# A change to a kernel

A Trainium2 kernel in raw Bass. Each change is traced through the code before it is run; then its result is given, and at the end why.

## The inputs

From the reference program:

~~~python
D_MODEL = 1024
BATCH = 1
SEQ = 256
DEPTH = 1
DEC_BATCH = 1
DEC_SEQ = 1024
PAST_LEN = 512
GRID_W = 64
D_A = D_MODEL
A_GROUPS = 4
A_CHUNK = 128
D_B = D_MODEL
POOL_WINDOWS = (2, 4, 8, 16)
B_GROUPS = len(POOL_WINDOWS)
B_GW = D_B // B_GROUPS
RET_HEADS = 4
RET_DV = D_MODEL // RET_HEADS
RET_DK = RET_DV // 2
RET_CHUNK = 128
PEER_HEADS = 8
PEER_NKEYS = 128
PEER_EXPERTS = PEER_NKEYS * PEER_NKEYS
PEER_DKEY = 256
PEER_TOPK = 16
PEER_BLOCK = 128
N_BRANCH = 3
EPS = 1e-6
IN_SPLITS = (D_A, D_A, D_B, RET_HEADS * RET_DK, RET_HEADS * RET_DK, RET_HEADS * RET_DV,
             RET_HEADS * RET_DV, RET_HEADS * RET_DV, N_BRANCH * D_MODEL)
IN_COLS = sum(IN_SPLITS)
IN_OFFSETS = tuple(int(o) for o in np.cumsum(IN_SPLITS)[:-1])
kernel_name = 'hybrid_gmlp_pool_retention_peer_flow_step'
_drawn_inputs = setup_inputs
def setup_inputs(seed: int = 0) -> dict:
    key = jax.random.key(seed)
    ks = jax.random.split(key, 21)
    f32 = jnp.float32
    nrm = lambda k, shape, s: jax.random.normal(k, shape, f32) * s
    base_logit = jnp.log(2.0 ** (5.0 + jnp.arange(RET_HEADS, dtype=f32)) - 1.0)
    return {
        'x_prompt': nrm(ks[0], (BATCH, SEQ, D_MODEL), 1.0),
        'x_sample': nrm(ks[1], (DEC_BATCH, DEC_SEQ, D_MODEL), 1.0),
        'state_ret': nrm(ks[2], (DEC_BATCH, DEPTH, 2, RET_HEADS, RET_DK, RET_DV), 1.0),
        'c': nrm(ks[3], (DEC_BATCH, D_MODEL), 1.0),
        'c_ctx': nrm(ks[4], (D_MODEL,), 1.0),
        'w_mod': nrm(ks[5], (DEPTH, D_MODEL, 6 * D_MODEL), 0.5 * D_MODEL ** -0.5),
        'b_mod': nrm(ks[6], (DEPTH, 6 * D_MODEL), 0.01),
        'norm_g': 1.0 + nrm(ks[7], (DEPTH, 2, D_MODEL), 0.02),
        'w_in': nrm(ks[8], (DEPTH, D_MODEL, IN_COLS), D_MODEL ** -0.5),
        'w_out': nrm(ks[9], (DEPTH, D_MODEL, D_MODEL), D_MODEL ** -0.5),
        'gmlp_ws': nrm(ks[10], (DEPTH, A_GROUPS, A_CHUNK, A_CHUNK), 0.5 * A_CHUNK ** -0.5),
        'gmlp_b': 1.0 + nrm(ks[11], (DEPTH, A_GROUPS, A_CHUNK), 0.02),
        'gmlp_ln_g': 1.0 + nrm(ks[12], (DEPTH, D_A), 0.02),
        'pool_w': nrm(ks[13], (DEPTH, B_GROUPS, B_GW, B_GW), B_GW ** -0.5),
        'pool_scale': 1.0 + nrm(ks[14], (DEPTH, D_B), 0.02),
        'ret_decay': base_logit[None, None, :] + nrm(ks[15], (DEPTH, 2, RET_HEADS), 0.1),
        'peer_wq': nrm(ks[16], (DEPTH, D_MODEL, PEER_HEADS * PEER_DKEY), D_MODEL ** -0.5),
        'peer_subkeys': nrm(ks[17], (DEPTH, PEER_HEADS, 2, PEER_NKEYS, PEER_DKEY // 2), (PEER_DKEY // 2) ** -0.5),
        'peer_u': nrm(ks[18], (DEPTH, PEER_EXPERTS, D_MODEL), D_MODEL ** -0.5),
        'peer_v': nrm(ks[19], (DEPTH, PEER_EXPERTS, D_MODEL), 0.5),
        'final_norm_g': 1.0 + nrm(ks[20], (D_MODEL,), 0.02),
    }
def setup_inputs(seed=0):
    import zlib
    import numpy as np
    out = dict(_drawn_inputs(seed))
    spreads = {}
    factors = {'gmlp_b': 200.0,
     'gmlp_ln_g': 200.0,
     'pool_scale': 140.678,
     'final_norm_g': 26.975,
     'state_ret': 23.272,
     'peer_wq': 5.366,
     'peer_subkeys': 5.408,
     'peer_u': 6.06,
     'peer_v': 5.387}
    for name, (base, spread) in spreads.items():
        noise = np.random.default_rng([zlib.crc32(name.encode()), seed]).standard_normal(out[name].shape)
        drawn = base * np.exp(spread * noise) if base else spread * noise
        out[name] = __import__('jax').numpy.asarray(drawn.astype(out[name].dtype))
    for name, factor in factors.items():
        out[name] = (out[name] * factor).astype(out[name].dtype)
    return out
~~~

## The kernel

This version passes the check below. Parts that the changes do not touch are left out, as marked.

~~~python
from contextlib import ExitStack
from dataclasses import dataclass
import numpy as np
import concourse.bass as bass
from concourse import mybir
ALU = mybir.AluOpType
ACT = mybir.ActivationFunctionType
AX = mybir.AxisListType
F32 = mybir.dt.float32
U32 = mybir.dt.uint32
P = 128
D = 1024
KD = D // P
CTX = 256
LAT = 1024
T = CTX + LAT
NC = T // P
CC = CTX // P
# ... lines 19 to 22 left out
GW = D // G
HEADS = 4
DK = 128
DV = 256
PH = 8
NK = 128
TOP = 16
UW = 512
# ... lines 31 to 36 stand in the diff
LHS = 8
KEEP = 6
ROWS = P
NR = NC * ROWS
ACT_LAG, PE_LAG = 1, 3
# ... lines 42 to 51 stand in the diff
    return ((at[:, None] >= at[None, :] - a) & (at[:, None] <= at[None, :] + b)).astype(np.float64)
def pool_constants():
# ... lines 54 to 68 left out
    first, last = half * rows // 2 - a, (half + 1) * rows // 2 - 1 + b
# ... lines 70 to 77 left out
    pair, g, qq = rr // 32, rr // 16 % 2, rr % 16
# ... lines 79 to 87 left out
class Event:
# ... lines 89 to 102 left out
    y: int = -1
    e: int = -1
# ... lines 105 to 116 stand in the diff
    def add(self, kind, n=0, unit=None, unit_tiles=None, pe=0.0, act=0.0, dve=0.0, **kw):
        ev = Event(kind, n=n, t=self.tiles if n else -1, cost=(pe, act, dve), **kw)
        if unit is not None:
            if not self.units or self.units[-1] != unit:
                self.units.append(unit)
                ev.first = True
            ev.u = len(self.units) - 1
            self.last[ev.u] = self.tiles + (unit_tiles or n) - 1
        self.tiles += n
        self.front.append(ev)
        return ev
    def norm(self, ev):
        ev.q, self.norms = self.norms, self.norms + 1
    def square(self, ev):
        ev.s, self.squares = self.squares, self.squares + 1
    def gate(self, ev):
        ev.x, self.gates = self.gates, self.gates + 1
    def silu(self, ev):
        ev.y, self.silus = self.silus, self.silus + 1
    def takes(self, ev, what):
        ev.e = len(self.ins)
        self.ins.append(what)
    def hs(self, p):
        ev = self.add("hs", i=p, act=2.6, dve=2.6)
        self.norm(ev)
        self.square(ev)
    def ht(self, p):
# ... lines 144 to 149 stand in the diff
        segs = max(1, nch // 4)
        for h in range(HEADS):
# ... lines 152 to 163 stand in the diff
                self.at["kt", G_, h, it] = ev.t
                self.at["sc", G_, h, it] = ev.t + 1
            def second(it):
                ev = self.add("sB", 2, g=G_, h=h, i=it, z=self.states, pe=2.8, act=1.4, dve=1.0)
                self.states += 1
                self.at["o", G_, h, it] = ev.t
# ... lines 170 to 184 stand in the diff
            for i in range(nch):
# ... lines 186 to 192 stand in the diff
                for b in range(2 if G_ else 1):
# ... lines 194 to 196 left out
                    if n and b == 0:
# ... lines 198 to 203 stand in the diff
        self.pools += n
        self.at["pw", G_, step] = ev.t + n - 1
    def group(self, k):
        cs = GROUPS[k]
# ... lines 208 to 213 left out
        ev = self.add("ln1", g=k, dve=.5)
# ... lines 215 to 264 left out
        def h2c(i):
# ... lines 266 to 268 left out
        for i in range(n + 2):
            if i < n:
                h2a(i)
            if 1 <= i <= n:
# ... lines 273 to 317 stand in the diff
        for e, n in enumerate(takes):
            k = self.front[n].g
# ... lines 320 to 323 left out
    def merge(self):
# ... lines 325 to 327 left out
        for k, cs in enumerate(GROUPS):
# ... lines 329 to 335 left out
        self.loaded, self.tail, self.x_at, self.gt_at, row = set(), [], 0, 0, 0
        for n, ev in enumerate(self.front):
            self.events.append(ev)
            self.spare(row, n + 1)
# ... lines 340 to 348 stand in the diff
            self.events.append(ev)
# ... lines 350 to 377 left out
        self.eng, self.sem, self.n = eng, sem, 0
    def step(self, ins):
        self.n += 1
        return ins.then_inc(self.sem, 1)
# ... lines 382 to 384 left out
    def link(self, ins):
        self.step(ins)
        self.settle()
def build(nc, a):
    plan = Plan()
    units, last, at, ins = plan.units, plan.last, plan.at, plan.ins
    with ExitStack() as ctx:
        def sb(name, shape, dt=F32):
            return ctx.enter_context(nc.sbuf_tensor(name, shape, dt))
        def sem(name):
            return ctx.enter_context(nc.semaphore(name))
        slots = sb("slots", [P, SLOTS, 2 * D])
        ring = sb("ring", [P, 2, KD * UW])
        arena = sb("arena", [P, 14848])
        def view(at0, n, text=None, **kw):
            v = arena[:, at0:at0 + n]
            return v.rearrange(text, **kw) if text else v
        def unit(u):
            return ring[:, u % 2, :].rearrange("p (k n) -> p k n", k=KD)
        width = [len(cs) * P for cs in STAGES]
# ... lines 405 to 412 stand in the diff
        zb = [view(0, 4 * w, "p (c d) -> p c d", d=UW) for w in width]
        S = view(12 * D, D, "p (r b d) -> p r b d", r=2, b=2)
        m8h = view(13 * D, UW)
        pw = view(13 * D + UW, D, "p (g b n) -> p g b n", g=2, b=2)
        A = view(0, 3 * D, "p (c d) -> p c d", c=3)
# ... lines 418 to 424 left out
        qp = view(10 * D, 2 * UW, "p (b n) -> p b n", b=2)
        qpT = view(11 * D, 2 * UW, "p (b n) -> p b n", b=2)
# ... lines 427 to 433 stand in the diff
        qd = tmp[:, 2, :].rearrange("p (b r n) -> p b r n", b=2, r=2)
# ... lines 435 to 439 left out
        fold = sb("fold", [P, HALF])
# ... lines 441 to 448 left out
        dots = sb("dots", [P, LHS])
# ... lines 450 to 456 stand in the diff
        s1 = sb("s1", [P, KD, 2])
        pk = sb("pk", [P, 2, 4, KD])
# ... lines 459 to 475 left out
        tv = sb("tv", [P, 2, TOP])
        ti = sb("ti", [P, 2, TOP], U32)
        tf = sb("tf", [P, 2, TOP])
        rest = sb("rest", [P, NK])
# ... lines 480 to 493 left out
        def bank(t):
            return ps[:, 2 + t % BANKS, :]
        hTd = nc.dram_tensor("hT_scratch", [NC, P, KD, P], F32, kind="Internal").ap()
# ... lines 497 to 500 left out
        m8d = nc.dram_tensor("mask_scratch", [HEADS, P, UW], F32, kind="Internal").ap()
        modd = nc.dram_tensor("mod_scratch", [8, D], F32, kind="Internal").ap()
# ... lines 503 to 509 stand in the diff
        full = [sem(f"full_{b}") for b in range(BANKS)]
        freed = [sem(f"freed_{b}") for b in range(BANKS)]
        unit_in = [sem(f"unit_in_{b}") for b in range(2)]
        x_in = [sem(f"x_in_{b}") for b in range(5)]
        x1_out = [sem(f"x1_out_{c}") for c in range(NC)]
        h2_out = [sem(f"h2_out_{c}") for c in range(NC)]
        o_out = [sem(f"o_out_{b}") for b in range(INS)]
        pool_out = [sem(f"pool_out_{b}") for b in range(2)]
        in_in = [sem(f"in_in_{b}") for b in range(INS)]
        h2R_in = [sem(f"h2R_in_{b}") for b in range(2)]
        row_in = [sem(f"row_in_{b}") for b in range(SLOTS)]
        acc_free = [s["acc0_free"], s["acc1_free"]]
        def filled(eng, t):
            eng.wait_ge(full[t % BANKS], t // BANKS + 1)
        def emptied(eng, t):
            eng.wait_ge(freed[t % BANKS], t // BANKS + 1)
# ... lines 526 to 529 left out
        def before(G_, ctx_count, lat_count):
# ... lines 531 to 536 stand in the diff
        def _(sp):
            def load_unit(u):
# ... lines 539 to 541 left out
                dst, done = ring[:, u % 2, :], unit_in[u % 2]
                if what == "late":
                    for b in range(2):
                        sp.dma_start(dst[:, b * 2 * D:(b + 1) * 2 * D], a["wlate"][2 * n + b]).then_inc(done, 16)
# ... lines 546 to 553 left out
                else:
                    src = {"wmod": ("wmod", n), "head": ("whead", 2 * n), "head2": ("whead", 2 * n + 1),
                           "wz": ("wz", n), "wa": ("wa", n), "wgb": ("wgb", n), "wout": ("wout", n)}
                    name, row = src[what] if what != "mlat" else ("mlat", 2 * n + units[u][2])
                    sp.dma_start(dst, a[name][row]).then_inc(done, 16)
            def load_x(p):
# ... lines 560 to 595 stand in the diff
                    for r in range(2):
# ... lines 597 to 603 left out
                elif k == "z" and ev.i == 0:
                    if ev.j == 0:
# ... lines 606 to 612 stand in the diff
                    sp.dma_start(pw.rearrange("p g b n -> p (g b n)"), a["poolw"][:, ev.j * D:(ev.j + 1) * D]
                                 ).then_inc(s["pw_in"], 16)
                elif k == "pw":
                    for n in range(ev.n):
                        b = (ev.y + n) % 2
                        emptied(sp, ev.t + n)
                        for c2 in range(2):
                            c = c2 if ev.g == 0 else CC + 4 * ev.j + 2 * n + c2
                            sp.dma_start(yd[c][:, ev.i * GW:(ev.i + 1) * GW], inb[:, b, c2 * GW:(c2 + 1) * GW]
                                         ).then_inc(pool_out[b], 16)
# ... lines 623 to 630 stand in the diff
                            sp.wait_ge(x1_out[c], 16)
                        sp.wait_ge(s["h2_done"], BASE[g])
                    for i, c in enumerate(cs):
                        sp.dma_start(hTg(g)[:, :, i * P:(i + 1) * P], hTd[c]).then_inc(s["hg_in"], 16)
                elif k == "gln":
# ... lines 636 to 642 stand in the diff
                            sp.wait_ge(h2_out[c], 16)
                        filled(sp, at["h2c", GROUPS[g - 1][-1]])
# ... lines 645 to 647 left out
                elif k == "ln1":
                    g = ev.g
                    if g < 2:
# ... lines 651 to 657 stand in the diff
                elif k == "gmod":
                    sp.wait_ge(s["modd_out"], 16)
                    filled(sp, at["tr", ev.g])
                    for v in range(3):
                        row = 4 * of_latents(GROUPS[ev.g][0]) + v
                        sp.dma_start(gmod[:, v, :], modd[row:row + 1, :].to_broadcast([P, D])
                                     ).then_inc(s["gm_in"], 16)
# ... lines 665 to 682 left out
            sp.wait_ge(s["y_out"], 16 * NC)
        @block.gpsimd
        def _(pool):
            st = Steps(pool, s["pool_step"])
# ... lines 687 to 692 stand in the diff
            st.step(g.iota(relb, [[-1, P]], base=0, channel_multiplier=1,
# ... lines 694 to 705 left out
            st.step(g.affine_select(out=ident[:, :], in_=ident[:, :], compare_op=ALU.not_equal, fill=1.0,
                                    base=0, pattern=[[-1, P]], channel_multiplier=1))
            st.link(g.affine_select(out=fold[:, :], in_=fold[:, :], compare_op=ALU.not_equal, fill=1.0,
# ... lines 709 to 714 stand in the diff
            pool.sem_inc(s["pool_consts"], 1)
            pool.wait_ge(s["exps_done"], 1)
            for h in range(HEADS):
                st.step(g.affine_select(out=m8[:, h, 0:P], in_=m8[:, h, 0:P], compare_op=ALU.is_ge,
                                        fill=0.0, base=0, pattern=[[1, P]], channel_multiplier=-1))
                st.step(g.affine_select(out=m8[:, h, P:2 * P], in_=m8[:, h, P:2 * P], compare_op=ALU.is_ge,
                                        fill=0.0, base=0, pattern=[[-1, P]], channel_multiplier=1))
            st.settle()
            pool.sem_inc(s["mask_done"], 1)
            for R in range(NR):
# ... lines 725 to 738 stand in the diff
            A_ = nc.scalar.activation
            for dst, name in ((cond[:, :], "cond"), (bmod[:, :], "bmod"), (ng[:, :], "ng"),
                              (decay[:, :], "decay"), (bsp[:, :], "bsp"), (mix[:, :], "mix"),
# ... lines 742 to 748 stand in the diff
            A_(lg[:, 3, :], lg[:, 2, :], ACT.Ln).then_inc(s["lg_ln"], 1)
            eng.wait_ge(s["lg_done"], 1)
            eng.wait_ge(s["pool_consts"], 1)
# ... lines 752 to 782 left out
            for ev in plan.events:
# ... lines 784 to 818 left out
                elif k == "hs":
# ... lines 820 to 823 left out
                    A_(junk, xin[ev.i][:, 1, :], ACT.Square, accum_out=sqs[:, ev.s % 4, 1:2]
                       ).then_inc(s["sq_done"], 1)
# ... lines 826 to 832 stand in the diff
                    for b in range(2):
                        kk = 2 * ev.j + b
# ... lines 835 to 843 stand in the diff
                    if ev.h:
                        eng.wait_ge(s["sm_done"], scans_by(ev.g, ev.h))
                    dst = (qT if k == "hq" else kT)[ev.g]
                    A_(dst[:, ev.j * w:(ev.j + 1) * w], bank(t)[:, 0:w], ACT.Copy,
                       scale=1.0 if k == "hq" else float(DK ** -0.5)).then_inc(freed[t % BANKS], 1)
                elif k == "hv":
                    filled(eng, t)
                    A_(vv[ev.g][:, 2 * ev.j:2 * ev.j + 2, :], bank(t).rearrange("p (c d) -> p c d", c=2),
                       ACT.Copy).then_inc(freed[t % BANKS], 1)
# ... lines 853 to 932 left out
                elif k == "h2c":
                    for b in range(2):
                        filled(eng, t + b)
                        A_(h2T[:, ev.i, 4 * b:4 * b + 4, :], bank(t + b).rearrange("p (k n) -> p k n", k=4),
                           ACT.Copy).then_inc(freed[(t + b) % BANKS], 1)
                elif k == "wq":
                    m, pairs = ev.i, 4 * len(GROUPS[ev.g])
                    if m < pairs:
                        filled(eng, t)
                        A_(qp[:, m % 2, :], bank(t), ACT.Copy).then_inc(freed[t % BANKS], 1)
                    if 1 <= m <= pairs:
# ... lines 944 to 949 stand in the diff
                    exps(ev.z)
        @block.tensor
        def _(pe):
            mm, transpose = nc.tensor.matmul, nc.tensor.transpose
            def room(t):
                if t >= BANKS:
                    pe.wait_ge(freed[t % BANKS], t // BANKS)
            def group(out, pairs):
                for n, (lhsT, rhs) in enumerate(pairs):
                    done = mm(out, lhsT, rhs, start=n == 0, stop=n == len(pairs) - 1)
                return done
            def row(R):
                p, g2, _, _, _ = row_of(R)
                n = R % ROWS
                start, stop = n == 16 * g2, n == 96 + 16 * g2 + 15
                pe.wait_ge(s["w_done"], R + 1)
                if start and p:
# ... lines 967 to 973 stand in the diff
            for ev in plan.events:
                k, t = ev.kind, ev.t
# ... lines 976 to 979 left out
                if ev.first:
                    pe.wait_ge(unit_in[ev.u % 2], unit_count(ev.u))
# ... lines 982 to 998 stand in the diff
                    pe.wait_ge(s["pk_done"], 1)
                    transpose(bank(t)[0:HALF, 0:P], pk.rearrange("p j v b -> p (j v b)"),
                              ident[:, :]).then_inc(full[t % BANKS], 1)
                elif k == "ht":
                    room(t)
                    pe.wait_ge(s["x_done"], 5)
                    for n in range(4):
                        kk, c = 2 * ev.j + n // 2, n % 2
                        done = transpose(bank(t)[:, n * P:(n + 1) * P],
                                         xin[ev.i][:, c, kk * P:(kk + 1) * P], ident[:, :])
                    done.then_inc(full[t % BANKS], 1)
# ... lines 1010 to 1019 stand in the diff
                elif k == "hv":
                    room(t)
# ... lines 1022 to 1026 left out
                    done.then_inc(full[t % BANKS], 1)
# ... lines 1028 to 1086 left out
                elif k == "pw":
# ... lines 1088 to 1090 left out
                    for n in range(ev.n):
                        room(t + n)
                        for c2 in range(2):
                            pairs = []
                            for b in range(2):
# ... lines 1096 to 1099 left out
                                pairs.append((src, pw[:, ev.i % 2, b, :]))
                            done = group(bank(t + n)[:, c2 * GW:(c2 + 1) * GW], pairs)
# ... lines 1102 to 1109 stand in the diff
                    room(t)
                    w2 = ring[:, ev.u % 2, :].rearrange("p (m k n) -> p m k n", m=2, k=KD)
# ... lines 1112 to 1115 left out
                    done.then_inc(full[t % BANKS], 1)
# ... lines 1117 to 1181 left out
        def _(dve):
# ... lines 1183 to 1200 left out
            def mod_columns(t, first_block):
                filled(dve, t)
                v.tensor_tensor(mod[:, first_block:first_block + 4, :],
                                bank(t)[:, 0:8].rearrange("p (b j) -> p b j", b=4),
                                bmod[:, first_block:first_block + 4].unsqueeze(2).to_broadcast([P, 4, 2]),
                                ALU.add).then_inc(freed[t % BANKS], 1)
# ... lines 1207 to 1210 left out
            def inverse_roots(q, n):
                dve.wait_ge(s["std_done"], q + 1)
                st.link(v.reciprocal(rsts[:, q % 4, 0:n], stds[:, q % 4, 0:n]))
# ... lines 1214 to 1223 stand in the diff
            def top16(values, spare, out_v, out_i):
                st.link(v.max(out_v[:, 0:8], values))
                st.step(v.max_index(out_i[:, 0:8], out_v[:, 0:8], values))
                st.link(v.match_replace(spare, out_v[:, 0:8], values, LOWEST))
# ... lines 1228 to 1238 stand in the diff
                st.step(v.tensor_copy(tf[:, :, :], ti[:, :, :]))
# ... lines 1240 to 1243 left out
                v.tensor_scalar(nmax[:, b, hd:hd + 1], best[:, 0:1], -1.0, None, ALU.mult
                                ).then_inc(s["top_done"], 1)
            def experts(ev):
# ... lines 1247 to 1259 left out
                for g2 in range(2):
                    for i in range(2):
                        here = picked[g2 * HALF:(g2 + 1) * HALF, :, :].rearrange("p v (q i) -> p v i q", i=2)
                        done = v.scalar_tensor_tensor(
# ... lines 1264 to 1281 left out
            for ev in plan.events:
# ... lines 1283 to 1312 left out
                elif k == "hs":
# ... lines 1314 to 1316 left out
                    for c in range(2):
# ... lines 1318 to 1333 stand in the diff
                        st.step(v.tensor_scalar(pk[:, j, 0, :], mod[:, 16:24, j], 0.5, None, ALU.mult))
# ... lines 1335 to 1431 left out
                elif k == "mix":
                    dve.wait_ge(s["tmp_free"], at["ga", ev.g, 1, ev.i] + 1)
                    for j in range(2):
                        filled(dve, t + j)
                        for b in range(2):
                            g2 = 2 * j + b
                            dst = A[:, ev.i, g2 * GW:(g2 + 1) * GW]
                            done = v.scalar_tensor_tensor(out=dst, in0=bank(t + j)[:, b * GW:(b + 1) * GW],
# ... lines 1440 to 1445 left out
                elif k == "rg":
# ... lines 1447 to 1452 left out
                    for r in range(2):
                        part = slice(r * DV, (r + 1) * DV)
                        done = v.scalar_tensor_tensor(out=o[:, part], in0=o[:, part],
# ... lines 1456 to 1502 left out
                    v.tensor_tensor(h, h, gmod[:, 2, :], ALU.add).then_inc(s["h2_done"], 1)
# ... lines 1504 to 1536 left out
        at = gm0 + 2 * D + h * DV
# ... lines 1538 to 1584 left out
~~~

## The check

Each version is built for the chip and then run in the instruction-level simulator with its race detector on. The run must end, and the outputs must be finite and agree with the reference within bounds. A version can fail by a data race, a semaphore race, a deadlock, NaN or inf, wrong values, a read of memory that it has not written, or a refusal by the build. The simulator fills memory that was never written with NaN and refuses most reads of bytes that still belong to an earlier tile. The race detector takes semaphore waits and drains, with what follows from them, as order. Queue order serves between TensorE's matmuls and transposes, except in the row-tile case below; on another engine it does not order a compute instruction's write after an earlier compute instruction's read, whatever the distance. It also counts as data races, when nothing orders them, two engines on one PSUM bank and 32-partition quadrant, reads included; two matmuls from different row tiles of one tiling mode into one bank and quadrant; and two Pool instructions in which different Q7 cores both read or both write the same 16 partitions, the cores being counted from each operand's start partition. A wait on an engine's compute instruction covers its earlier compute instructions. Most reads of SBUF or PSUM bytes last written under another tensor's name are refused, padding included.

## Change 1, to the kernel above

~~~diff
--- before.py
+++ after.py
@@ -31,6 +31,7 @@
 LOWEST = -3.0e38
 HALF = P // 2
 SLOTS = 8
+FEW = 6
 BANKS = 6
 TMPS = 3
 INS = 4
@@ -42,10 +43,10 @@
 RANK_LAG = 3
 LAST_PACE = 2.9
 STAGES = ((0, 1), tuple(range(CC, NC)))
-GROUPS = ((2,), (0, 1), (3, 4, 5), (6, 7), (8, 9))
+GROUPS = ((0, 1), (2, 3), (4, 5, 6), (7, 8, 9))
 ORDER = tuple(c for cs in GROUPS for c in cs)
 BASE = tuple(sum(len(cs) for cs in GROUPS[:k]) for k in range(len(GROUPS) + 1))
-FIRST = (1, 0)
+FIRST = (0, 1)
 def box_matrix(n, w):
     a, b = w // 2, w - 1 - w // 2
     at = np.arange(n)
@@ -105,12 +106,13 @@
     z: int = -1
     cost: tuple = (0.0, 0.0, 0.0)
     loads: tuple = ()
+    ready: tuple = ()
 class Plan:
     def __init__(self):
         self.front, self.units, self.last, self.at, self.ins = [], [], {}, {}, []
         self.tiles = self.norms = self.squares = self.gates = self.silus = 0
         self.scans = self.states = self.pools = 0
-        self.ready, self.prepared = {}, {}
+        self.ready, self.prepared, self.filler = {}, {}, iter(())
         self.make_front()
         self.events = []
         self.merge()
@@ -144,6 +146,10 @@
         for n in range(4):
             ev = self.add("ht", 1, i=p, j=n, pe=1.6, act=0.8)
             self.at["ht", p, n] = ev.t
+    def late(self, n):
+        self.at["mod", 4 + n] = self.add("late", 1, ("late", n), j=n, pe=4.5, act=.6).t
+    def fold(self, n):
+        self.at["fold", n] = self.add("fold", 1, j=n, pe=1.2, dve=.2).t
     def stage(self, G_):
         cs = STAGES[G_]
         nch = len(cs)
@@ -152,12 +158,15 @@
             for seg in range(segs):
                 ev = self.add("hq", 1, ("head", h, G_), g=G_, h=h, j=seg, pe=7.0 * nch / 8, act=.6)
                 self.at["q", G_, h, seg] = ev.t
+                self.fill()
             for seg in range(segs):
                 ev = self.add("hk", 1, ("head", h, G_), g=G_, h=h, j=seg, pe=7.0 * nch / 8, act=.6)
                 self.at["k", G_, h, seg] = ev.t
+                self.fill()
             for i in range(nch // 2):
                 ev = self.add("hv", 1, ("head", h, G_), g=G_, h=h, j=i, pe=7.0, act=.6)
                 self.at["v", G_, h, i] = ev.t
+                self.fill()
             def first(it):
                 ev = self.add("sA", 2, g=G_, h=h, i=it, z=self.scans, pe=1.9, act=.6, dve=1.0)
                 self.scans += 1
@@ -170,15 +179,20 @@
                 self.at["kv", G_, h, it] = ev.t + 1
             first(0)
             if G_ == FIRST[0]:
-                self.add("late", 1, ("late", 2 * h), j=2 * h, pe=9.8, dve=.2)
+                self.late(2 * h)
             for it in range(1, nch):
                 first(it)
                 second(it - 1)
             if G_ == FIRST[0]:
-                self.add("late", 1, ("late", 2 * h + 1), j=2 * h + 1, pe=9.8, dve=.2)
+                self.late(2 * h + 1)
+                self.fold(4 + 2 * h)
             second(nch - 1)
+            if G_ == FIRST[0]:
+                self.fold(5 + 2 * h)
         if G_ == FIRST[0]:
             self.add("pack", 1, pe=.3, act=.4, dve=1.0)
+        for _ in self.filler:
+            pass
         self.norm(self.add("on", g=G_, act=.2, dve=.4))
         step = 0
         for j in range(2):
@@ -186,7 +200,7 @@
                 ev = self.add("z", 1, ("wz", j, G_), g=G_, i=i, j=j, pe=7.0, act=.6)
                 self.at["z", G_, j, i] = ev.t
             if G_ and j:
-                self.add("gin", g=0)
+                self.add("gin", g=1)
             todo = [(g, half) for g in (2 * j, 2 * j + 1) for half in range(2 if G_ else 1)]
             for n, (g, half) in enumerate(todo):
                 unit = ("mlat", g, half) if G_ else ("mctx",)
@@ -198,6 +212,9 @@
                         self.pool_weights(G_, step + n - 1, todo[n - 1])
             self.pool_weights(G_, step + len(todo) - 1, todo[-1])
             step += len(todo)
+    def fill(self):
+        for _ in range(2):
+            next(self.filler, None)
     def pool_weights(self, G_, step, what):
         n = 2 if G_ else 1
         ev = self.add("pw", n, g=G_, i=what[0], j=what[1], z=step, y=self.pools, pe=1.8 * n, dve=.7 * n)
@@ -273,45 +290,66 @@
                 h2b(i - 1)
             if i >= 2:
                 h2c(i - 2)
-        if k == 0:
-            self.add("cin", g=1)
-        elif k < len(GROUPS) - 1:
+        if 1 <= k < len(GROUPS) - 1:
             self.add("gin", g=k + 1)
             self.add("gln", g=k + 1)
-        pairs = 4 * n
-        for m in range(pairs + RANK_LAG):
-            tiles = (m < pairs) + (1 <= m <= pairs) + (2 <= m <= pairs + 1)
-            if tiles:
-                ev = self.add("wq", tiles, ("wq", m // n, k) if m < pairs else None, unit_tiles=1, g=k, i=m,
-                              pe=7.0 * (m < pairs) + 1.6 * (1 <= m <= pairs) + 1.0 * (m >= 2), act=1.2)
-            if 2 <= m <= pairs + 1:
-                self.at["rank", k, m - 2] = ev.t + tiles - 1
-            if m >= RANK_LAG:
-                at = m - RANK_LAG
-                for hd in range(2):
-                    pair, i = divmod(at, n)
-                    for part in "abc":
-                        self.add("top" + part, g=k, i=at, h=2 * pair + hd, j=hd, c=cs[i], p=BASE[k] + i,
-                                 z=4 * BASE[k] + at, y=self.at["rank", k, at],
-                                 act=.8 * (hd == 0 and part == "c"), dve=3.3)
-                    if hd == 0 and at:
-                        pair, i = divmod(at - 1, n)
-                        self.ready[BASE[k] + i, pair] = len(self.front)
-        self.add("gsm", g=k, z=4 * BASE[k] + pairs - 1, act=.8, dve=2.0)
-        self.ready[BASE[k] + n - 1, 3] = len(self.front)
+    def query(self, k, m):
+        n, pairs = len(GROUPS[k]), 4 * len(GROUPS[k])
+        tiles = (m < pairs) + (1 <= m <= pairs) + (2 <= m <= pairs + 1)
+        ev = self.add("wq", tiles, ("wq", m // n, k) if m < pairs else None, unit_tiles=1, g=k, i=m,
+                      pe=7.0 * (m < pairs) + 1.6 * (1 <= m <= pairs) + 1.0 * (m >= 2), act=1.2)
+        if 2 <= m:
+            self.at["rank", k, m - 2] = ev.t + tiles - 1
+    def queries(self, k):
+        for m in range(4 * len(GROUPS[k]) + 2):
+            self.query(k, m)
+    def ranking(self, k):
+        cs = GROUPS[k]
+        n, pairs = len(cs), 4 * len(cs)
+        for m in range(RANK_LAG if k else 0):
+            self.query(k, m)
+            yield
+        for m in range(pairs):
+            if k and m + RANK_LAG < pairs + 2:
+                self.query(k, m + RANK_LAG)
+                yield
+            pair, i = divmod(m, n)
+            for hd in range(2):
+                for part in "abc":
+                    ev = self.add("top" + part, g=k, i=m, h=2 * pair + hd, j=hd, c=cs[i], p=BASE[k] + i,
+                                  z=4 * BASE[k] + m, y=self.at["rank", k, m],
+                                  act=.8 * (hd == 0 and part == "c"), dve=3.3)
+                    if part == "c" and hd == 0 and m:
+                        before, ib = divmod(m - 1, n)
+                        ev.ready = (BASE[k] + ib, before)
+                    yield
+        ev = self.add("gsm", g=k, z=4 * BASE[k] + pairs - 1, act=.8, dve=2.0)
+        ev.ready = (BASE[k] + n - 1, 3)
+        yield
     def make_front(self):
-        for p in (1, 2, 3, 4, 0):
+        for p in (0, 1, 2, 3, 4):
             self.hs(p)
             if p < 4:
-                u = p - 1 if p else 3
-                self.add("mod", 1, ("wmod", u), j=u, pe=9.8, dve=.2)
-        for p in (1, 2, 3, 4, 0):
+                ev = self.add("mod", 1, ("wmod", p), j=p, pe=4.5, act=.6)
+                self.at["mod", p] = ev.t
+                if p:
+                    self.fold(p - 1)
+        self.fold(3)
+        for p in (0, 1, 2, 3, 4):
             self.ht(p)
+        self.stage(0)
+        self.group(0)
+        self.queries(0)
+        self.add("lin")
+        self.filler = self.ranking(0)
         self.stage(1)
-        self.group(0)
-        self.stage(0)
         for k in range(1, len(GROUPS)):
             self.group(k)
+            for _ in self.ranking(k):
+                pass
+        for n, ev in enumerate(self.front):
+            if ev.ready:
+                self.ready[ev.ready] = n + 1
         takes = [n for n, ev in enumerate(self.front) if ev.e >= 0]
         start = {k: next(n for n, ev in enumerate(self.front) if ev.kind == "ln1" and ev.g == k)
                  for k in range(len(GROUPS))}
@@ -340,9 +378,20 @@
             while row + 1 <= due[n + 1] and self.ready[row_of(row)[0], row_of(row)[2]] <= n + 1:
                 self.row(row, n + 1)
                 row += 1
+            if ev.kind == "gsm" and ev.g == 0:
+                self.few = -(-(row + 1) // FEW) * FEW
         while row < NR + PE_LAG:
             self.row(row, len(self.front))
             row += 1
+    def slot(self, R):
+        return R % FEW if R < self.few else (FEW + R - self.few) % SLOTS
+    def use(self, R):
+        if R < self.few:
+            return R // FEW + 1
+        n = FEW + R - self.few
+        return n // SLOTS + (self.few // FEW if n % SLOTS < FEW else 1)
+    def displaced(self, R):
+        return R - FEW if R < self.few else R - SLOTS if R >= self.few + SLOTS - FEW else -1
     def row(self, R, n):
         self.events.append(Event("row", i=R))
         for ev in self.tail[:1]:
@@ -405,8 +454,10 @@
         xin = [slots[:, p, :].rearrange("p (c d) -> p c d", c=2) for p in range(NC // 2)]
         m8 = slots[:, 5, :].rearrange("p (h v) -> p h v", h=HEADS)
         grid = slots[:, 6, 0:UW].rearrange("p (v n) -> p v n", v=4)
-        early = slots[:, 7, :].rearrange("p (k t) -> p k t", k=KD)
-        hT = [view(4 * D, KD * w, "p (k t) -> p k t", k=KD) for w in width]
+        modrow = slots[:, 6, UW:3 * UW].rearrange("p (b n) -> p b n", b=2)
+        scond = slots[:, 6, 3 * UW:3 * UW + KD * 32].rearrange("p (k j) -> p k j", k=KD)
+        score = slots[:, 6:8, :].rearrange("p s (m n) -> p (s m) n", n=UW)
+        hT = [slots[:, 7, :].rearrange("p (k t) -> p k t", k=KD), view(4 * D, KD * LAT, "p (k t) -> p k t", k=KD)]
         qT = [view(0, w) for w in width]
         kT = [view(w, w) for w in width]
         vv = [view(2 * w, 2 * w, "p (c d) -> p c d", d=DV) for w in width]
@@ -427,7 +478,7 @@
         subk = view(12 * D, 2 * D)
         def hTg(k):
             n = len(GROUPS[k])
-            return view(4 * D, KD * n * P, "p (k t) -> p k t", k=KD)
+            return view(4 * D, KD * n * P, "p (k t) -> p k t", k=KD) if k else hT[0]
         tmp = sb("tmp", [P, TMPS, UW])
         kd = tmp[:, 0, :].rearrange("p (b r n) -> p b r n", b=2, r=2)
         sm = tmp[:, 1, :].rearrange("p (b n) -> p b n", b=2)
@@ -450,7 +501,7 @@
         gelus = sb("gelus", [P, LHS])
         wgts = sb("wgts", [P, LHS])
         cond = sb("cond", [P, KD * 2])
-        scond = sb("scond", [P, KD, 2])
+        sel = sb("sel", [P, 2])
         bmod = sb("bmod", [P, 48])
         ng = sb("ng", [P, 2 * KD])
         mod = sb("mod", [P, 48, 2])
@@ -503,7 +554,7 @@
         names = """const_in silu_done pool_consts decay_in lg_exp lg_u lg_ln lg_done exps_done mask_done
             m8_out m8_in mod_done pk_done modd_out lng_in subk_in psc_in pw_in hT_out hg_in state_in state_out
             sm_done state_done zero_done zv_done sq_done ms_done std_done x_done tmp_free gate_done in_free
-            h2_done gm_in top_done exp_done gsm_done idx_done dot_done w_done row_free
+            h2_done gm_in hl_in cond_done top_done exp_done gsm_done idx_done dot_done w_done row_free
             acc0_free acc1_free gt2_in yx_in y_sum y_sq y_ms y_std y_done y_out
             act_step dve_step pool_step""".split()
         s = {n: sem(n) for n in names}
@@ -531,6 +582,8 @@
             return 0 if G_ == FIRST[0] else (ctx_count, lat_count)[FIRST[0]]
         def scans_by(G_, h=HEADS):
             return before(G_, HEADS * CC, HEADS * (NC - CC)) + len(STAGES[G_]) * h
+        def slot(R):
+            return slots[:, plan.slot(R), :]
         last_rank = at["rank", 0, 4 * len(GROUPS[0]) - 1]
         block = ctx.enter_context(nc.Block())
         @block.sync
@@ -560,36 +613,36 @@
                 for c in range(2):
                     sp.dma_start(xin[p][:, c, :], a["x"][2 * p + c]).then_inc(x_in[p], 16)
             load_unit(0)
-            load_x(1)
+            load_x(0)
             load_unit(1)
-            for p in (2, 3, 4, 0):
+            for p in range(1, NC // 2):
                 load_x(p)
             for ev in plan.events:
                 if ev.first and 1 <= ev.u < len(units) - 1:
                     load_unit(ev.u + 1)
                 k = ev.kind
-                if k == "ht" and ev.j == 3:
+                if k == "ht" and ev.i and ev.j == 3:
                     emptied(sp, ev.t)
-                    for c in range(2):
-                        from_, n = (hT[1], 2 * ev.i - CC + c) if ev.i else (early, c)
-                        sp.dma_start(hTd[2 * ev.i + c], from_[:, :, n * P:(n + 1) * P]).then_inc(s["hT_out"], 16)
-                elif k == "cin":
-                    sp.wait_ge(s["hT_out"], 16 * NC)
+                    for c in range(2 * ev.i, 2 * ev.i + 2):
+                        sp.dma_start(hTd[c], hT[1][:, :, (c - CC) * P:(c - CC + 1) * P]).then_inc(s["hT_out"], 16)
+                elif k == "lin":
+                    sp.wait_ge(s["hT_out"], 16 * (NC - CC))
                     for c in GROUPS[0]:
                         sp.wait_ge(x1_out[c], 16)
-                    sp.wait_ge(s["h2_done"], BASE[1])
-                    for c in range(CC):
-                        sp.dma_start(hT[0][:, :, c * P:(c + 1) * P], hTd[c]).then_inc(s["hg_in"], 16)
+                        filled(sp, at["h2c", c])
+                    filled(sp, last_rank)
+                    for c in range(CC, NC):
+                        sp.dma_start(hT[1][:, :, (c - CC) * P:(c - CC + 1) * P], hTd[c]).then_inc(s["hl_in"], 16)
                 elif k == "hq" and ev.j == 0:
                     if ev.h:
                         sp.wait_ge(s["state_done"], scans_by(ev.g, ev.h))
                         filled(sp, at["kv", ev.g, ev.h - 1, len(STAGES[ev.g]) - 1])
                     if ev.g:
+                        if ev.h == 0:
+                            filled(sp, last_rank)
+                            sp.wait_ge(s["m8_out"], 16)
                         for r in range(2):
                             sp.dma_start(S[:, r, 0, :], a["state"][r, ev.h]).then_inc(s["state_in"], 16)
-                    else:
-                        filled(sp, last_rank)
-                        sp.wait_ge(s["m8_out"], 16)
                         sp.dma_start(m8h, m8d[ev.h]).then_inc(s["m8_in"], 16)
                 elif k == "sB":
                     emptied(sp, ev.t)
@@ -606,7 +659,7 @@
                         for b in (2, 3):
                             sp.wait_ge(o_out[b], 32 * scans_by(ev.g) // INS)
                         sp.dma_start(psc, a["psc"]).then_inc(s["psc_in"], 16)
-                        if ev.g == 0:
+                        if ev.g:
                             filled(sp, last_rank)
                     else:
                         filled(sp, at["pw", ev.g, 3 if ev.g else 1])
@@ -623,8 +676,7 @@
                 elif k == "gin":
                     g = ev.g
                     cs = GROUPS[g]
-                    sp.wait_ge(s["hT_out"], 16 * NC)
-                    if g == 0:
+                    if g == 1:
                         filled(sp, at["z", 1, 1, 7])
                     else:
                         for c in GROUPS[g - 1]:
@@ -636,7 +688,7 @@
                     g = ev.g
                     if g < 2:
                         filled(sp, at["pw", FIRST[g], 7 if FIRST[g] else 3])
-                    if g == 1:
+                    if g == 0:
                         sp.wait_ge(s["state_out"], 16 * 2 * HEADS)
                     if g:
                         for c in GROUPS[g - 1]:
@@ -651,7 +703,7 @@
                         G_ = FIRST[g]
                         emptied(sp, at["pw", G_, 7 if G_ else 3])
                         for b in range(2):
-                            sp.wait_ge(pool_out[b], 32 * (8 + 2 * g))
+                            sp.wait_ge(pool_out[b], 32 * (2 + 8 * g))
                         for b in range(INS):
                             sp.wait_ge(o_out[b], 32 * scans_by(G_) // INS)
                     sp.wait_ge(s["sq_done"], 5 + BASE[g])
@@ -687,6 +739,8 @@
             g = nc.gpsimd
             st.step(g.memset(ident[:, :], 0.0))
             st.step(g.memset(fold[:, :], 0.0))
+            st.step(g.memset(sel[:, :], 0.0))
+            st.step(g.memset(scond, 0.0))
             relf, relb, rowf, rowb = (grid[:, v, :] for v in range(4))
             st.step(g.iota(relf, [[1, P]], base=0, channel_multiplier=-1,
                            allow_small_or_imprecise_dtypes=True))
@@ -709,6 +763,9 @@
                                     base=0, pattern=[[-1, HALF]], channel_multiplier=1))
             st.step(g.affine_select(out=fold[:, :], in_=fold[:, :], compare_op=ALU.not_equal, fill=1.0,
                                     base=-HALF, pattern=[[-1, HALF]], channel_multiplier=1))
+            for b in range(4):
+                st.link(g.affine_select(out=sel[:, :], in_=sel[:, :], compare_op=ALU.not_equal, fill=1.0,
+                                        base=-32 * b, pattern=[[-1, 2]], channel_multiplier=1))
             st.step(g.tensor_scalar(relf, relf, 0.0, None, ALU.max))
             st.step(g.tensor_scalar(relb, relb, 0.0, None, ALU.max))
             st.settle()
@@ -725,14 +782,16 @@
                 p, g2, pair, col, head = row_of(R)
                 if R == 0:
                     pool.wait_ge(s["m8_out"], 16)
-                    pool.wait_ge(s["hT_out"], 16 * NC)
+                    pool.wait_ge(s["hT_out"], 16 * (NC - CC))
+                if R == plan.few:
+                    pool.wait_ge(s["idx_done"], 8 * BASE[1])
                 pool.wait_ge(s["idx_done"], 2 * pair_number(p, pair) + head % 2 + 1)
-                if R >= SLOTS:
-                    pool.wait_ge(s["row_free"], R - SLOTS + 1)
+                if plan.displaced(R) >= 0:
+                    pool.wait_ge(s["row_free"], plan.displaced(R) + 1)
                 g.indirect_dma_start(
-                    out=slots[:, R % SLOTS, :], out_offset=None, in_=a["peer"],
+                    out=slot(R), out_offset=None, in_=a["peer"],
                     in_offset=bass.IndirectOffsetOnAxis(ap=idxR[:, p % KEEP, g2, col:col + 1], axis=0),
-                ).then_inc(row_in[R % SLOTS], 16)
+                ).then_inc(row_in[plan.slot(R)], 16)
         @block.scalar
         def _(eng):
             st = Steps(eng, s["act_step"])
@@ -742,7 +801,8 @@
                               (fg[:, :], "fg")):
                 eng.dma_start(dst, a[name]).then_inc(s["const_in"], 16)
             eng.wait_ge(s["const_in"], 16 * 7)
-            A_(scond.rearrange("p k j -> p (k j)"), cond[:, :], ACT.Silu).then_inc(s["silu_done"], 1)
+            eng.wait_ge(s["pool_consts"], 1)
+            A_(scond[:, :, 0:2], cond.rearrange("p (k j) -> p k j", k=KD), ACT.Silu).then_inc(s["silu_done"], 1)
             eng.wait_ge(s["decay_in"], 1)
             A_(lg[:, 1, :], lg[:, 0, :], ACT.Exp, scale=-1.0).then_inc(s["lg_exp"], 1)
             eng.wait_ge(s["lg_u"], 1)
@@ -826,7 +886,7 @@
                     root(ev.q, 2)
                 elif k == "ht":
                     G_ = int(ev.i > 0)
-                    dst = hT[1][:, :, (ev.i - 1) * 2 * P:ev.i * 2 * P] if ev.i else early
+                    dst = hT[1][:, :, (ev.i - 1) * 2 * P:ev.i * 2 * P] if ev.i else hT[0]
                     filled(eng, t)
                     if ev.j == 0:
                         eng.wait_ge(s["mod_done"], 1)
@@ -835,9 +895,19 @@
                         e = A_(dst[:, kk, :], bank(t)[:, b * 2 * P:(b + 1) * 2 * P],
                                ACT.Identity, scale=s1[:, kk, G_:G_ + 1], bias=mod[:, kk, G_:G_ + 1])
                     e.then_inc(freed[t % BANKS], 1)
+                elif k in ("mod", "late"):
+                    n = ev.j + 4 * (k == "late")
+                    filled(eng, t)
+                    if n >= 2:
+                        filled(eng, at["fold", n - 2])
+                    A_(modrow[:, n % 2, :], bank(t), ACT.Copy).then_inc(freed[t % BANKS], 1)
                 elif k in ("hq", "hk"):
                     w = min(UW, width[ev.g])
                     filled(eng, t)
+                    if k == "hq" and ev.h == 0 and ev.j == 0 and ev.g == 1:
+                        eng.wait_ge(s["h2_done"], BASE[1])
+                        for c in GROUPS[0]:
+                            eng.wait_ge(h2_out[c], 16)
                     if k == "hq" and ev.h == 0 and ev.j == 0 and ev.g == FIRST[0]:
                         eng.wait_ge(s["mask_done"], 1)
                         eng.dma_start(m8d.rearrange("h p v -> p h v"), m8).then_inc(s["m8_out"], 16)
@@ -944,6 +1014,10 @@
                         t1 = t + (m < pairs)
                         filled(eng, t1)
                         A_(qpT[:, (m - 1) % 2, :], bank(t1), ACT.Copy).then_inc(freed[t1 % BANKS], 1)
+                    if ev.g == 0 and m >= 2:
+                        t2 = at["rank", 0, m - 2]
+                        filled(eng, t2)
+                        A_(score[:, m - 2, :], bank(t2), ACT.Copy).then_inc(freed[t2 % BANKS], 1)
                 elif k == "topc" and ev.j == 0 and ev.i:
                     exps(ev.z - 1)
                 elif k == "gsm":
@@ -967,7 +1041,7 @@
                     pe.wait_ge(acc_free[g2], p)
                 for j in range(2):
                     done = mm(ps[j * HALF:(j + 1) * HALF, g2, :], lhs[:, R % LHS, :],
-                              slots[:, R % SLOTS, D + j * UW:D + (j + 1) * UW], start=start, stop=stop)
+                              slot(R)[:, D + j * UW:D + (j + 1) * UW], start=start, stop=stop)
                 done.then_inc(s["row_free"], 1)
             pe.wait_ge(s["silu_done"], 1)
             pe.wait_ge(s["pool_consts"], 1)
@@ -982,17 +1056,26 @@
                 w = unit(ev.u)
                 if k == "mod":
                     room(t)
-                    for b in range(4):
-                        done = group(bank(t)[:, 2 * b:2 * b + 2],
-                                     [(w[:, kk, b * P:(b + 1) * P], scond[:, kk, :]) for kk in range(KD)])
+                    for kk in (0, 2, 4, 6, 1, 3, 5, 7):
+                        b = kk // 2
+                        done = mm(bank(t)[32 * b:32 * b + 32, :], scond[:, kk, :], w[:, kk, :],
+                                  start=kk % 2 == 0, stop=kk % 2 == 1)
                     done.then_inc(full[t % BANKS], 1)
                 elif k == "late":
                     room(t)
                     w2 = ring[:, ev.u % 2, :].rearrange("p (m k n) -> p m k n", m=2, k=KD)
+                    for m in range(2):
+                        for kk in (0, 2, 4, 6, 1, 3, 5, 7):
+                            b = kk // 2
+                            done = mm(bank(t)[32 * b:32 * b + 32, m * DV:(m + 1) * DV], scond[:, kk, :], w2[:, m, kk, :],
+                                      start=kk % 2 == 0, stop=kk % 2 == 1)
+                    done.then_inc(full[t % BANKS], 1)
+                elif k == "fold":
+                    room(t)
+                    emptied(pe, at["mod", ev.j])
                     for b in range(4):
-                        done = group(bank(t)[:, 2 * b:2 * b + 2],
-                                     [(w2[:, b // 2, kk, b % 2 * P:(b % 2 + 1) * P], scond[:, kk, :])
-                                      for kk in range(KD)])
+                        done = mm(bank(t)[:, 2 * b:2 * b + 2], modrow[:, ev.j % 2, b * P:(b + 1) * P], sel[:, :],
+                                  start=True, stop=True)
                     done.then_inc(full[t % BANKS], 1)
                 elif k == "pack":
                     room(t)
@@ -1010,10 +1093,10 @@
                 elif k in ("hq", "hk"):
                     room(t)
                     n = min(UW, width[ev.g])
-                    for p in ((2 * ev.j + 1, 2 * ev.j + 2) if ev.g else ()):
-                        emptied(pe, at["ht", p, 3])
-                    if ev.g == 0:
-                        pe.wait_ge(s["hg_in"], 16 * BASE[2])
+                    if ev.g:
+                        pe.wait_ge(s["hl_in"], 16 * (NC - CC))
+                    else:
+                        emptied(pe, at["ht", 0, 3])
                     c0 = P * (k == "hk")
                     group(bank(t)[:, 0:n], [(w[:, kk, c0:c0 + P], hT[ev.g][:, kk, ev.j * n:(ev.j + 1) * n])
                                             for kk in range(KD)]).then_inc(full[t % BANKS], 1)
@@ -1102,8 +1185,8 @@
                         done.then_inc(full[(t + n) % BANKS], 1)
                 elif k in ("v", "u", "ga", "rg", "gb"):
                     room(t)
-                    if k == "v" and ev.first and ev.j == 0:
-                        pe.wait_ge(s["hg_in"], 16 * BASE[ev.g + 1])
+                    if k == "v" and ev.first and ev.j == 0 and ev.g:
+                        pe.wait_ge(s["hg_in"], 16 * (BASE[ev.g + 1] - CC))
                     group(bank(t), [(hTg(ev.g)[:, kk, ev.i * P:(ev.i + 1) * P], w[:, kk, :])
                                     for kk in range(KD)]).then_inc(full[t % BANKS], 1)
                 elif k == "gc":
@@ -1214,10 +1297,10 @@
             def row(R):
                 p, g2, _, _, _ = row_of(R)
                 dve.wait_ge(h2R_in[g2], 32 * (p + 1))
-                dve.wait_ge(row_in[R % SLOTS], 16 * (R // SLOTS + 1))
+                dve.wait_ge(row_in[plan.slot(R)], 16 * plan.use(R))
                 if R >= LHS:
                     dve.wait_ge(s["w_done"], R - LHS + 1)
-                u = slots[:, R % SLOTS, 0:D]
+                u = slot(R)[:, 0:D]
                 v.tensor_tensor_reduce(out=u, in0=u, in1=h2R[:, g2, :], scale=1.0, scalar=0.0,
                                        op0=ALU.mult, op1=ALU.add,
                                        accum_out=dots[:, R % LHS:R % LHS + 1]).then_inc(s["dot_done"], 1)
@@ -1228,11 +1311,15 @@
                 st.link(v.max(out_v[:, 8:16], spare))
                 st.link(v.max_index(out_i[:, 8:16], out_v[:, 8:16], spare))
             def rank_sides(ev):
-                filled(dve, ev.y)
+                if ev.g:
+                    filled(dve, ev.y)
+                else:
+                    emptied(dve, ev.y)
+                found = bank(ev.y) if ev.g else score[:, ev.i, :]
                 for side in range(2):
                     f = 2 * ev.j + side
-                    top16(bank(ev.y)[:, f * NK:(f + 1) * NK], rest[:, :], tv[:, side, :], ti[:, side, :])
-                if ev.j:
+                    top16(found[:, f * NK:(f + 1) * NK], rest[:, :], tv[:, side, :], ti[:, side, :])
+                if ev.g and ev.j:
                     dve.sem_inc(freed[ev.y % BANKS], 1)
             def rank_sums(ev):
                 b, hd = ev.z % 2, ev.j
@@ -1318,16 +1405,14 @@
                         here = xin[ev.i][:, c, :]
                         done = v.tensor_scalar(here, here, rsts[:, ev.q % 4, c:c + 1], None, ALU.mult)
                     done.then_inc(s["x_done"], 1)
-                elif k == "mod":
+                elif k == "fold":
                     mod_columns(t, 4 * ev.j)
                     if ev.j == 3:
                         emptied(dve, t)
                         v.scalar_tensor_tensor(out=s1[:, :, :], in0=mod[:, 8:16, :], scalar=1.0,
                                                in1=ng[:, 0:8].unsqueeze(2).to_broadcast([P, KD, 2]),
                                                op0=ALU.add, op1=ALU.mult).then_inc(s["mod_done"], 1)
-                elif k == "late":
-                    mod_columns(t, 16 + 4 * ev.j)
-                    if ev.j == 7:
+                    if ev.j == 11:
                         emptied(dve, t)
                 elif k == "pack":
                     for j in range(2):
~~~

### Trace

1. The hunks in order.
 - Constants: `FEW = 6`; GROUPS starts with (0, 1); FIRST = (0, 1), so the context stage runs first.
 - Plan: `late`, `fold`, `fill`, `query`, `queries` and `ranking` are new; group 0's ranking becomes filler inside stage 1. `slot`, `use` and `displaced` renumber the gather slots.
 - Views: `modrow` and `scond` go to slot 6, `score` covers slots 6 and 7, hT[0] and hTg(0) are slot 7. `sel` is new; semaphores `hl_in` and `cond_done` are new.
 - SP: hT_out now covers latent chunks only, `lin` replaces `cin`, `gin` loses its hT_out wait, and m8h loads in the latent stage.
 - Pool: `scond` and `sel` are set up, hT_out becomes 16*8, and R == few waits on idx_done.
 - ACT: writes `modrow` and `score`; Silu writes a strided `scond`.
 - PE: `mod` and `late` use four column tiles, then `fold`; hg_in waits skip group 0.
 - DVE: mod_columns moves to `fold`; ranking reads `score` for group 0.

2. Mod arithmetic. `scond[:, kk, :]` is 128x32, so quadrant b holds the partial sum for kk = 2b, 2b+1. Could a start flag erase a neighbour's sum? The Trainium skill's PSUM page makes the zero region one bank by the written quadrants. The four quadrants differ, kk = 0, 2, 4, 6 start and 1, 3, 5, 7 accumulate. In `late`, half m=0 is finished before m=1 starts, and data is kept. All operands use one row tile, so the row-tile collision does not arise.

3. Fold. `base=-32 * b` with pattern -1 puts ones at partition 32b+j, column j, for j = 0, 1. Four partials are therefore summed per output column. Columns 2..31 of `scond` are memset zero before pool_consts, and ACT now waits pool_consts before Silu. Blocks 4*j for j = 0..11 cover 0..47. `sel` is memset before a `st.link` on `fold`, and each later select on `sel` is linked.

4. modrow reuse. ACT writes `modrow[:, n % 2]` after `filled(eng, at["fold", n - 2])`. For n=2 that is fold 0, issued beside mod 1. For n=7 (late 3) that is fold 5, issued at the end of h=0. For n=11 it is fold 9, at the end of h=2. Each precedes its waiter, so no cycle. PE waits `emptied(pe, at["mod", ev.j])` before reading.

5. Slot numbering. R = 0..5 use slots 0..5, use 1. R = few gives n = 6, slot 6, use 0 + 1 = 1. R = few+2 gives n = 8, slot 0, use 1 + few//6, and displaces few-6, which held slot 0. R = few+8 gives slot 6, use 2, displacing few. The counts agree. `few` is at least row+1 at gsm, so rows emitted before gsm lie below it; Pool's `8 * BASE[1]` = 16 matches 8 pairs times 2 heads.

6. `score` over older bytes. Slot 7 was hT[0]: its last readers are group 0 matmuls, before the rank tile ACT waits for. Slot 6 held `modrow` and `scond` (PE reads, earlier on the same queue) and `grid`, which is ordered through exps_done and mask_done. DVE waits `emptied(dve, ev.y)` before reading. Rows enter slots 6 and 7 only after idx_done 16. These close.

7. S and m8h. They share 12D..14D with `subk`. SP waits `filled(sp, last_rank)` and m8_out at h == 0 before both loads. Closed.

8. hT[1] before group 0. ACT writes it in `ht`, at arena 4D..12D (4096..12288). SP then issues eight DMAs reading it: `sp.dma_start(hTd[c], hT[1][:, :, ...]).then_inc(s["hT_out"], 16)`. Who writes those bytes later? Group 0 runs before `lin`. One later writer is its `wq`, which has `A_(qp[:, m % 2, :], bank(t), ACT.Copy)` with `qp = view(10 * D, ...)`, columns 10240..11263, exactly hT[1]'s k = 6 block. qpT at 11D covers k = 7.

9. Is there a wait between? Only hT_out reports those reads finished. Its printed waits are `lin`, issued after `queries(0)`, and Pool at R == 0, whose gathers serve rows ready only after ranking. ACT's qp write at m = 0 has `filled(eng, t)` alone. That leads to PE's wq matmul, its weight unit and h2T, and back through DVE and the group's matmuls.

10. Does that chain reach hT_out indirectly? Before the change `gin` for group 0 waited `s["hT_out"], 16 * NC` ahead of loading hTg, and PE's `v` waited hg_in, carrying the order to all of group 0. Now group 0 has no `gin`, and PE's wait carries `and ev.g`. Stage 0 is entered through `emptied(pe, at["ht", 0, 3])`, which says nothing of the stores. An unseen full wait at 16 * NC = 160 would not be met, as only 128 arrives, so it would have to appear in the diff. Parts of SP's and ACT's streams are left out; none is assumed to help.

11. Could later DMAs on SP's queue imply completion? The Trainium skill's DMA page says completion is not FIFO per issuing engine and that the full semaphore is the order available. So unit_in, o_out or pool_out do not cover the hT_out reads. The gap stands, however long it is in time.

12. Remaining places. `lin` waits hT_out 128, x1_out, h2c and last_rank before overwriting 4D..12D. PE waits hl_in 128 from eight DMAs. ACT waits h2_done 2 and h2_out before qT over A. `gin` for group 1 follows `lin` in SP order, so its source is complete; hg_in 16*(BASE-CC) counts chunks 2 onward. No deadlock is seen.

13. Weighing. The arithmetic, slot counts and semaphore totals hold. The fault found is the write after an unfinished DMA read: group 0's `qp` and `qpT` over hT[1] while the hT_out stores are unordered with them. The values would probably be right in time, but the detector goes by order, not by distance. The forecast is a data race in SBUF; the remaining doubt is a link in the left-out lines.

Verdict before the run: it fails with a data race (chance of passing: 24 in 100).

### Result

The version passed the check. It also gave the right result on a Trainium2 chip.

## Why change 1 passed

A near version deadlocked:

~~~text
DeadlockException: Deadlock detected!
simulate(): machine quiescent with 5 timeline(s) still parked — deadlock:
  Core 0: SP waits for an instruction of its own.
  Core 0: SP is stuck at I-460 (EventSemaphore, just before kernel.py:686): x1_out_7 (Sem184) is 0 and must be >= 16. SP I-816 (DMACopy, kernel.py:719) would add 16, but comes 196 instructions after this wait, on the same engine.
  Core 0: PE is stuck at I-22692 (EventSemaphore, just after kernel.py:1043): unit_in_1 (Sem171) is 480 and must be >= 496. SP I-465 (DMACopy, kernel.py:611) would add 16, but comes 4 instructions after I-460, where SP is stuck; 34 more instructions would add to it.
[cut]
~~~

From that version to this one:

~~~diff
--- before.py
+++ after.py
@@ -201,5 +201,5 @@
                 self.at["z", G_, j, i] = ev.t
             if G_ and j:
-                self.add("gin", g=0)
+                self.add("gin", g=1)
             todo = [(g, half) for g in (2 * j, 2 * j + 1) for half in range(2 if G_ else 1)]
             for n, (g, half) in enumerate(todo):
~~~

The line that could most easily have broken the new group order is `self.add("gin", g=1)` in `stage`. Group 0 now runs before stage 1 and reads its input from `hT[0]` in slot 7, so the reload made during stage 1 must serve group 1. SP's handler says `if g == 1:` and waits on `at["z", 1, 1, 7]`; any other g takes `for c in GROUPS[g - 1]:`.

The near version differs only by `g=0` there. `GROUPS[-1]` is (7, 8, 9), so SP waited on the last group's output while still in stage 1. The message shows this: `x1_out_7` is 0, and the DMA that would raise it, I-816, stands 196 instructions later on SP itself. PE then starved on `unit_in_1`, 480 of 496, because its load I-465 is behind I-460. The rule comes from code and message: an engine cannot pass a wait that only its own later instruction meets.

The overlap of `qp` with `hT[1]` also holds. The hT_out stores only read SBUF. The Trainium skill's DMA page says that when a later descriptor on one queue of one SDMA engine completes, an earlier one has finished reading. The `wq` unit is loaded later by SP, and PE waits for it. That the detector counts this is likely; the message does not say.

The trace in hindsight. Step 11 went wrong: "So unit_in, o_out or pool_out do not cover the hT_out reads." It took the skill's statement about completion order and left out the neighbouring one: a later descriptor's completion does guarantee that earlier ones on that engine and queue have finished reading. The hazard in steps 8 to 10 is a write after a DMA read, so only the reading matters. Both the stores and the unit loads are issued by `sp.dma_start`, and the 128-partition SBUF side permits all 16 engines; the same spread for the unit loads' sources is likely. Step 9 had already traced ACT's `qp` write back to PE's weight unit, so the order was in hand; its sentence "Only hT_out reports those reads finished" made the same slip as step 11.

Step 12 gave `gin` one line, that it follows `lin`, and never evaluated its `else` branch. Putting g=0 into `GROUPS[g - 1]` would have shown `GROUPS[-1]`, and thus why the changed constant matters. The slot and fold counts of steps 4 and 5 recount correctly.

To carry over. When groups are reordered, evaluate each `GROUPS[g - 1]` style wait for the g actually passed, including 0. For a write after a DMA read, check whether a waited later DMA on the same queue and engines already ends the read.
